# A change to a kernel

A Trainium2 kernel in raw Bass. Each change is traced through the code before it is run; then its result is given, and at the end why.

## The inputs

From the reference program:

~~~python
D_MODEL = 2048
BATCH = 1
SEQ = 256
DEPTH = 1
CTX_LEN = 256
GRID_W = 64
N_DIR = 2
D_MIX = D_MODEL
SSD_WIDTH = D_MIX // 2
GDN_WIDTH = D_MIX - SSD_WIDTH
SSD_HEAD_DIM = 64
SSD_HEADS = SSD_WIDTH // SSD_HEAD_DIM
SSD_GROUPS = 2
SSD_HEADS_PER_GROUP = SSD_HEADS // SSD_GROUPS
SSD_STATE = 128
SSD_CONV_DIM = SSD_WIDTH + 2 * SSD_GROUPS * SSD_STATE
GDN_HEAD_DIM = 128
GDN_HEADS = GDN_WIDTH // GDN_HEAD_DIM
GDN_CONV_DIM = 3 * GDN_WIDTH
CONV_K = 5
CHUNK = 128
EPS = 1e-6
OFF_XBC = D_MIX
OFF_DT = OFF_XBC + SSD_CONV_DIM
OFF_QKV = OFF_DT + N_DIR * SSD_HEADS
OFF_BETA = OFF_QKV + GDN_CONV_DIM
OFF_ALPHA = OFF_BETA + N_DIR * GDN_HEADS
IN_DIM = OFF_ALPHA + N_DIR * GDN_HEADS
DEPTH_2 = 2
ATTN_WIDTH = D_MODEL // 2
CONV_WIDTH = D_MODEL - ATTN_WIDTH
N_HEADS = 8
HEAD_DV = ATTN_WIDTH // N_HEADS
HEAD_DK = HEAD_DV // 2
N_CONV_GROUPS = 8
CONV_K_2 = 3
D_FF = 4 * D_MODEL
NUM_BUCKETS = 32
MAX_DISTANCE = 128
MAX_EXACT = NUM_BUCKETS // 2
Q_BLOCK = 128
NEG = -1e30
def setup_inputs(seed=0):
    out = dict(first_inputs(seed))
    for name, value in second_inputs(seed + 1).items():
        if name != "x":
            out[name + "_2"] = value
    return out
def setup_inputs(seed=0):
    import zlib
    import numpy as np
    out = dict(_drawn_inputs(seed))
    spreads = {}
    factors = {'conv_ssd_b': 4.064,
     'ssd_d': 2.739,
     'gdn_norm_w': 3.864,
     'q_norm_g_2': 7.083,
     'k_norm_g_2': 5.802,
     'lambda_q1_2': 2.673,
     'subln_g_2': 4.763}
    for name, (base, spread) in spreads.items():
        noise = np.random.default_rng([zlib.crc32(name.encode()), seed]).standard_normal(out[name].shape)
        drawn = base * np.exp(spread * noise) if base else spread * noise
        out[name] = jnp.asarray(drawn.astype(out[name].dtype))
    for name, factor in factors.items():
        out[name] = (out[name] * factor).astype(out[name].dtype)
    return out
~~~

## The kernel

This version passes the check below. Parts that the changes do not touch are left out, as marked.

~~~python
import math
import numpy as np
import concourse.bass as bass
from concourse import mybir
from contextlib import ExitStack
F32 = mybir.dt.float32
F32R = mybir.dt.float32r
ACT = mybir.ActivationFunctionType
ALU = mybir.AluOpType
AX = mybir.AxisListType
ds = bass.ds
P = 128
D = 2048
KT = D // P
L = 256
T = 512
C = T // P
ROW = 64
HG = 8
# ... lines 20 to 25 stand in the diff
DK = 64
BUCKETS = 32
# ... lines 28 to 35 stand in the diff
U_WOUT = U_SSD + 2 * TS
# ... lines 37 to 46 stand in the diff
N_CONST = KEEP + (6 + 2 * LEVELS) * P
DIST = 384
# ... lines 49 to 69 left out
    def put(name, k, a):
        at = CONST[name] + k * P
        out[:, at:at + P] = a
# ... lines 73 to 90 left out
def bucket_rows():
# ... lines 92 to 96 left out
    large = exact + (ratio * np.float32(BUCKETS - exact)).astype(np.int32)
# ... lines 98 to 103 stand in the diff
        self.n = c + i * (4 * groups)
        self.raw = c % RAW
        self.turn = c // RAW + i * groups
        self.slot = c % SPL
        self.bank = c % 2
    def ahead(self, k):
        return Unit(self.c + k, self.i, self.groups)
class Chain:
    def __init__(self, eng, sem):
        self.eng, self.sem, self.base, self.n = eng, sem, 0, 0
    def begin(self, i, per, start=0):
        self.before, self.per = self.base + self.n, per
        self.base, self.n = i * per + (self.before - start * per), 0
    def end(self, turns):
        assert self.n == self.per, f"{self.n} counted instructions in a turn, not {self.per}"
        self.base, self.n = self.before + turns * self.per, 0
    def add(self, instruction):
        instruction.then_inc(self.sem, 1)
        self.n += 1
    def wait(self):
        self.eng.wait_ge(self.sem, self.base + self.n)
    def link(self, instruction):
        self.add(instruction)
        self.wait()
def build(nc, stream, x_dram, const_dram, bucket_dram, par_dram, rel_dram, out_dram, scratch):
    ctx = ExitStack()
    with ctx:
        def sem(name):
            return ctx.enter_context(nc.semaphore(name))
        arena = ctx.enter_context(nc.sbuf_tensor("arena", [P, 53200], F32))
        top = {"at": 0}
        def put(name, cols, dt=F32, at=None):
            if at is None:
                at = top["at"]
                top["at"] = at + 4 * cols
            assert at + 4 * cols <= 4 * 53200, (name, at + 4 * cols - 4 * 53200)
            assert at % 32 == 0, (name, at)
            return nc.alloc_sbuf_tensor_at(name, [P, cols], dt, offset=ARENA0 + at)
        ARENA0 = nc.sbuf_base - 4 * 53200
        raw = [put(f"raw{r}", D) for r in range(RAW)]
        w_hi = [put(f"w_hi{s}", D, F32R) for s in range(SPL)]
        w_lo = [put(f"w_lo{s}", D, F32R) for s in range(SPL)]
        a_hi = put("a_hi", KT * T, F32R)
        a_lo = put("a_lo", KT * T, F32R)
        X_RES = top["at"]
# ... lines 149 to 151 left out
        by_dist = put("by_dist", DIST, at=4 * (RAW * D + 2 * SPL * D + 2 * KT * T + 16 + DIST))
        keep = put("keep", KEEP)
# ... lines 154 to 159 stand in the diff
        wk_s = put("wk_s", TS * 80)
        scans = top["at"]
        xr = put("xr", KT * T)
# ... lines 163 to 175 stand in the diff
        top["at"] = scans
        g_pad = [put(f"g_pad{j}", w) for j, w in enumerate((272, 528, 528))]
        g_acc = [put(f"g_acc{j}", w, at=X_RES + 4 * a) for j, (w, a) in enumerate(((264, 0), (520, 264), (520, 784)))]
# ... lines 179 to 204 left out
        s_C = put("s_C", 8 * P)
# ... lines 206 to 211 stand in the diff
        h_lo = put("h_lo", KT * L, F32R)
        mo = put("mo", KT * L, at=shared + 4 * KT * L)
        bias = put("bias", 2 * HEADS * L, at=4 * (RAW * D + 2 * SPL * D + KT * L))
# ... lines 215 to 232 left out
        psum = [ctx.enter_context(nc.psum_tensor(f"bank{k}", [P, 512], F32)) for k in range(8)]
        def K(name, k=0, w=P):
            at = CONST[name] + k * P
            return keep[:, at:at + w] if at < KEEP else masks[:, at - KEEP:at - KEEP + w]
        def par(name, k=0, w=1):
            at = PAR[name][0]
            return pars[:, ds(at + k, w)] if not isinstance(k, int) else pars[:, at + k:at + k + w]
# ... lines 240 to 247 stand in the diff
            vn_mm vn_ready s_mm s_ready o_mm osq_ready oss o_rs head_done bc_pad bc_conv bc_ready b_turned
# ... lines 249 to 254 left out
        S = {n: sem(n) for n in names}
        def split_act(act, u):
            act.wait_ge(raw_ready[u.raw], (u.turn + 1) * 16)
            if u.c >= SPL:
                act.wait_ge(unit_done, u.n - SPL + 1)
            act.copy(w_hi[u.slot][:], raw[u.raw][:]).then_inc(hi_ready, 1)
# ... lines 261 to 277 stand in the diff
            acc = psum[u.bank][:, 0:n]
            first, final = (order[0], order[-1]) if order else (0, KT - 1)
            for k in order or range(*part):
                if comes and k in comes[1]:
                    pe.wait_ge(comes[0], comes[1][k])
                wh, wl = (w[u.slot][:, k * P:(k + 1) * P] for w in (w_hi, w_lo))
                pe.matmul(acc, wh, lo[:, k, 0:n], start=(k == first), stop=False)
                pe.matmul(acc, wl, hi[:, k, 0:n], start=False, stop=False)
                last = pe.matmul(acc, wh, hi[:, k, 0:n], start=False, stop=(k == final))
            if part[1] == KT:
                last.then_inc(unit_done, 1)
        u_hi3, u_lo3 = (a[:].rearrange("p (k t) -> p k t", t=T) for a in (a_hi, a_lo))
        y_hi3, y_lo3 = (a[:, 0:KT * L].rearrange("p (k t) -> p k t", t=L) for a in (a_hi, a_lo))
        h_hi3, h_lo3 = (a[:].rearrange("p (k t) -> p k t", t=L) for a in (h_hi, h_lo))
        def leave(eng, k):
            eng.drain().then_inc(S["left"], 1)
            eng.wait_ge(S["left"], 4 * k)
        def d3(ap, n):
            return ap.rearrange("p (a b) -> p a b", b=n)
# ... lines 297 to 302 left out
        def bc(ap2, n):
            return ap2.unsqueeze(2).broadcast_to([P, ap2.shape[1], n])
# ... lines 305 to 307 left out
        def tiles(eng, g, per, body, own=None):
            if g == 0:
                with eng.Fori(0, 2) as i:
                    if own:
                        own.begin(i, per)
                    for t in range(2):
                        body(i, t, True)
                if own:
                    own.end(2)
            else:
                for t in range(4, TS):
                    body(0, t, t + 1 < TS)
# ... lines 320 to 330 left out
        def _(sp):
# ... lines 332 to 349 stand in the diff
                sp.dma_start(out_dram[q * 512:(q + 1) * 512, :].rearrange("(k p) t -> p k t", p=P),
                             d3(x_res[:, q * 4 * L:(q + 1) * 4 * L], L)).then_inc(S["out_done"], 16)
            sp.wait_ge(S["out_done"], 64)
            sp.wait_ge(S["rel_out"], 32)
        @block.gpsimd
        def _(pool):
            own = Chain(pool, S["pool_own"])
# ... lines 357 to 383 stand in the diff
            with pool.Fori(0, HG) as i:
                pool.wait_ge(S["s_ready"], i * 6 + 1)
                pool.tensor_copy(g_w[:], wk_g[:, ds(i * 48, 48)]).then_inc(S["gw_ready"], 1)
                pool.wait_ge(S["l_ready"], i + 1)
                for level in range(LEVELS):
# ... lines 389 to 392 left out
                    for d in range(2):
                        m = pool.tensor_tensor(d3(g_M[level % 2][:, d * 512:d * 512 + 512], P),
# ... lines 395 to 408 stand in the diff
            for e in range(1 + 2 * LAYERS):
# ... lines 410 to 414 left out
                src, ready, at = (mo, S["mo_ready"], 0) if e == 0 else (x_res, S["sx_upd"], (e - 1) * KT)
# ... lines 416 to 435 left out
        def _(pe):
# ... lines 437 to 447 left out
            pe.wait_ge(S["ld_par"], 32)
# ... lines 449 to 486 stand in the diff
                        unit_mm(pe, Unit(U_GDN + 4 + j, i), u_hi3, u_lo3, T if j in (1, 2) else L, part=(k0, k1))
# ... lines 488 to 531 left out
                for step in range(4):
# ... lines 533 to 549 left out
                    for d in range(2):
# ... lines 551 to 554 left out
                        if step < 3:
                            mm(psum[2 + d][:, 0:P], g_ke[:, b * P:(b + 1) * P], v, start=True, stop=True).then_inc(S["s_mm"], 1)
                        if step >= 2:
                            a = d * 2 + c
                            m = mm(psum[4][:, c * P:(c + 1) * P], v, g_A[:, a * P:(a + 1) * P],
                                   start=False, stop=(step == 3), skip_group_check=True)
                m.then_inc(S["o_mm"], 1)
# ... lines 562 to 573 stand in the diff
            unit_mm(pe, Unit(U_SSD + 1), u_hi3, u_lo3, L)
# ... lines 575 to 581 left out
            for g in range(2):
                def tile(i, t, more):
# ... lines 584 to 598 left out
# ... lines 599 to 604 stand in the diff
                        for c in range(2):
                            o = psum[7][e * 64:e * 64 + 64, c * P:(c + 1) * P]
                            for d in range(2):
# ... lines 608 to 611 left out
                                m = mm(o, s_H[:, s:s + 64], s_C[:, b * P:(b + 1) * P], start=False, stop=(d == 1),
                                       skip_group_check=True)
                    m.then_inc(S["y_mm"], 1)
                tiles(pe, g, 0, tile)
                pe.wait_ge(S["grp_sq"], g + 1)
# ... lines 617 to 623 stand in the diff
            pe.wait_ge(S["turned_ready"], 16)
            for k in range(8):
                if k >= 6:
                    pe.wait_ge(S["flip_read"], k - 5)
                mm(psum[2 + k % 6][:], K("flip"), turned[:, k * 512:(k + 1) * 512], start=True, stop=True).then_inc(S["flip_mm"], 1)
# ... lines 629 to 707 left out
        def _(act):
            own = Chain(act, S["act_own"])
            f = act.activation
            def root(out, in_, tmp, scale, last, bias=None):
                own.link(f(tmp, in_, ACT.Ln, bias=EPS_C, scale=scale))
# ... lines 713 to 761 stand in the diff
                bank = psum[v.bank]
                m = act.copy(rows4(g_pad[j][:, 2:PADW]), d3(bank[:, 0:L], ROW))
                if j:
                    m = act.copy(g_pad[j][:, PADW:PADW + L], bank[:, L:T])
                m.then_inc(S["pad_ready"], 1)
                split_act(act, v.ahead(2))
# ... lines 768 to 774 left out
            def head(i, more):
# ... lines 776 to 819 left out
                f(g_X[:, 0:L], psum[4][:, 0:L], ACT.Square).then_inc(S["osq_ready"], 1)
# ... lines 821 to 828 stand in the diff
            act.preload_act_table_set(LOG_EXP)
            with act.Fori(0, HG - 1) as i:
                own.begin(i, 3)
# ... lines 832 to 838 stand in the diff
                act.wait_ge(unit_done, u.n + 1)
# ... lines 840 to 873 left out
            for g in range(2):
                def tile(i, t, more):
# ... lines 876 to 878 left out
                    f(s_C[:, T:2 * T], psum[4][:], ACT.Exp).then_inc(S["s_exp"], 1)
# ... lines 880 to 883 left out
# ... lines 884 to 890 stand in the diff
            act.dma_start(d3(x_res[:], L), x_dram[:, 0:L].rearrange("(k p) t -> p k t", p=P)).then_inc(S["x_loaded"], 16)
            def projected4(i):
                for j in range(4):
                    u = Unit(U_WOUT + j, i)
                    act.wait_ge(unit_done, u.n + 1)
                    act.copy(mo[:, ds(i * (4 * L) + j * L, L)], psum[u.bank][:, 0:L]).then_inc(S["mo_ready"], 1)
# ... lines 897 to 921 left out
            for l in range(LAYERS):
# ... lines 923 to 987 left out
                for kind, q in MLP_ORDER:
                    def turn_(i, j):
                        u = Unit(c + j, i)
                        if kind == "up":
                            at = (l * FQ + q) * KT + j + 1
                            act.wait_ge(unit_done, u.n + 1)
                            f(hbuf[:, (j % 2) * L:(j % 2) * L + L], psum[u.bank][:, 0:L], ACT.Relu).then_inc(S["relu_ready"], 1)
                            split_act(act, u.ahead(2))
# ... lines 996 to 1004 stand in the diff
            own = Chain(dve, S["dve_own"])
            tt, ts, stt = dve.tensor_tensor, dve.tensor_scalar, dve.scalar_tensor_tensor
            def conv(pad, acc, n, weight):
                own.link(ts(acc[:, 0:n], pad[:, 0:n], weight(0), None, ALU.mult))
                for k in range(1, TAPS):
                    m = stt(acc[:, 0:n], pad[:, k:k + n], weight(k), acc[:, 0:n], ALU.mult, ALU.add)
# ... lines 1011 to 1042 stand in the diff
            dve.wait_ge(S["sm_soft"], 1)
# ... lines 1044 to 1049 stand in the diff
                b = d3(psum[3][:, d * 192:d * 192 + 192], 48)
                dve.tensor_copy(cum3[:, :, d * 16:d * 16 + 16], b[:, :, d * 16:d * 16 + 16])
# ... lines 1052 to 1057 stand in the diff
                return wk_g[:].rearrange("p (h k d c) -> p h k d c", k=6, d=2, c=C)[:, :, kind]
# ... lines 1059 to 1064 left out
            for d in range(2):
# ... lines 1066 to 1068 left out
                tt(head_cols(3)[:, :, d], by_head(tm3[:, :, 64:80])[:, :, d], by_head(exp3[:, :, 32:48])[:, :, d], ALU.mult)
# ... lines 1070 to 1090 stand in the diff
                for d in range(2):
# ... lines 1092 to 1150 left out
                dve.wait_ge(S["o_rs"], i + 1)
# ... lines 1152 to 1166 stand in the diff
                dve.wait_ge(S["bc_pad"], j + 1)
                if j:
                    dve.wait_ge(S["bc_ready"], j)
                conv(s_pad, s_acc, 520 if j < 2 else 262,
                     lambda k: par("conv_ssd", (8 + j) * TAPS + k)).then_inc(S["bc_conv"], 1)
            def conv_tile(i, t):
# ... lines 1173 to 1178 stand in the diff
            for g in range(2):
                def tile(i, t, more):
# ... lines 1181 to 1191 left out
# ... lines 1192 to 1197 stand in the diff
                    for d in range(2):
# ... lines 1199 to 1221 left out
                    dve.wait_ge(S["y_mm"], i * 2 + (t + 1))
# ... lines 1223 to 1234 stand in the diff
                tt(a_lo[:, x], x_res[:, x], a_hi[:, x], ALU.subtract).then_inc(S["y_ready"], 1)
            lam = d3(par("lam", 0, LAYERS * 4 * DK), DK)
            own.link(tt(d3(b_s[:, 0:4 * DK], DK), lam[:, 0:8:2], lam[:, 1:8:2], ALU.mult))
            dve.tensor_reduce(small[:, 16:20], d3(b_s[:, 0:4 * DK], DK), AX.X, ALU.add).then_inc(S["lam_d"], 1)
# ... lines 1239 to 1265 left out
                def low(g):
                    dve.wait_ge(S["h_hi_ready"], e * 8 + g + 1)
                    tt(h_lo[:, g * T:(g + 1) * T], hbuf[:, (g % 2) * T:(g % 2) * T + T], h_hi[:, g * T:(g + 1) * T],
                       ALU.subtract).then_inc(S["h_ready2"], 1)
# ... lines 1270 to 1279 left out
            for l in range(LAYERS):
# ... lines 1281 to 1345 left out
                def add_to_x(i, c, j, signal):
                    u = Unit(c + j, i)
                    dve.wait_ge(unit_done, u.n + 1)
                    x = x_res[:, ds(i * (4 * L) + j * L, L)]
# ... lines 1350 to 1356 stand in the diff
# ... lines 1357 to 1360 left out
                for kind, q in MLP_ORDER:
                    def turn_(i, j):
                        if kind == "up":
# ... lines 1364 to 1367 left out
                            tt(a_lo[:, tile], hbuf[:, (2 + j % 2) * L:(3 + j % 2) * L], a_hi[:, tile], ALU.subtract
# ... lines 1369 to 1375 stand in the diff
def run(eng, turn, last):
    with eng.Fori(0, 3 if last else 4) as i:
        for j in range(4):
            turn(i, j)
    if last:
        for j in range(4):
            turn(3, j)
# ... lines 1383 to 1385 left out
def kernel(**inputs):
# ... lines 1387 to 1397 left out
    z, x, bc = columns(w_in[:, 0:2048]), columns(w_in[:, xbc:xbc + 1024]), columns(w_in[:, xbc + 1024:dt])
# ... lines 1399 to 1413 left out
    stream = np.concatenate(parts)
# ... lines 1415 to 1418 left out
    def par(name, v):
        at, w = PAR[name]
        assert v.shape == (P, w), (name, v.shape)
        pars[:, at:at + w] = v
# ... lines 1423 to 1456 left out
    scratch = [nc.dram_tensor("by_distance", (2 * HEADS, DIST), F32, kind="Internal").ap(),
               nc.dram_tensor("bias_table", (P, 2 * HEADS * L), F32, kind="Internal").ap()]
# ... lines 1459 to 1461 left out
~~~

## The check

Each version is built for the chip and then run in the instruction-level simulator with its race detector on. The run must end, and the outputs must be finite and agree with the reference within bounds. A version can fail by a data race, a semaphore race, a deadlock, NaN or inf, wrong values, a read of memory that it has not written, or a refusal by the build. The simulator fills memory that was never written with NaN and refuses most reads of bytes that still belong to an earlier tile. The race detector takes semaphore waits and drains, with what follows from them, as order. Queue order serves between TensorE's matmuls and transposes, except in the row-tile case below; on another engine it does not order a compute instruction's write after an earlier compute instruction's read, whatever the distance. It also counts as data races, when nothing orders them, two engines on one PSUM bank and 32-partition quadrant, reads included; two matmuls from different row tiles of one tiling mode into one bank and quadrant; and two Pool instructions in which different Q7 cores both read or both write the same 16 partitions, the cores being counted from each operand's start partition. A wait on an engine's compute instruction covers its earlier compute instructions. Most reads of SBUF or PSUM bytes last written under another tensor's name are refused, padding included.

## Change 1, to the kernel above

~~~diff
--- before.py
+++ after.py
@@ -20,6 +20,7 @@
 TS = 8
 TAPS = 5
 EPS = 1e-6
+SMALL_AT = 7776
 BIG = 1e30
 LEVELS = 7
 HEADS = 8
@@ -28,8 +29,9 @@
 LAYERS = 2
 LOG_EXP = "natural_log_exp_and_others"
 FQ = 4
+N_GATE = 16
 U_ADA = 0
-U_SMALL = 48
+U_SMALL = 48 - N_GATE
 U_GDN = U_SMALL + 1
 U_BC = U_GDN + 4 * HG
 U_SSD = U_BC + 4
@@ -37,10 +39,12 @@
 U_LAYER = U_WOUT + KT
 N_IN2 = 6 * HEADS
 N_LAYER = N_IN2 + KT + 2 * FQ * KT
-N_UNITS = U_LAYER + LAYERS * N_LAYER
+N_SEQ = U_LAYER + LAYERS * N_LAYER
+N_UNITS = N_SEQ + N_GATE
 RAW = 4
 SPL = 2
-EARLY = 8
+PAIRS = 4
+GATE_ROW = 32
 CONST = {"ident": 0, "ones": P, "flip": 2 * P, "blk": 3 * P, "sel": 4 * P}
 KEEP = 4 * P + 8
 CONST.update({"tri": KEEP, "pos": KEEP + 2 * P, "neg": KEEP + 4 * P, "level": KEEP + 6 * P})
@@ -98,6 +102,12 @@
     bucket = np.where(n < exact, n, np.minimum(large, BUCKETS - 1))
     bucket = np.where(dist < 0, BUCKETS, bucket)
     return (np.arange(BUCKETS + 1)[:, None] == bucket[None, :]).astype(np.float32)
+def ada_group(g):
+    return g // 2 + (4 if g % 2 == 0 else 0)
+def stream_row(n):
+    if not isinstance(n, int):
+        return n + N_GATE
+    return ada_group(n // 4) * 4 + n % 4 if n < U_SMALL else n + N_GATE
 class Unit:
     def __init__(self, c, i=0, groups=1):
         self.c, self.i, self.groups = c, i, groups
@@ -154,6 +164,7 @@
         pars = put("pars", (N_PAR + 7) // 8 * 8)
         mods = put("mods", 96)
         cols = put("cols", 8)
+        cs = put("cs", 2 * KT)
         shared = top["at"]
         masks = put("masks", N_CONST - KEEP)
         wk_g = put("wk_g", HG * 48)
@@ -163,13 +174,12 @@
         xsq = put("xsq", 2 * T)
         rs1 = put("rs1", T)
         ln1 = put("ln1", T)
-        mrow = put("mrow", 512)
-        cs = put("cs", 2 * KT)
+        mrow = [put(f"mrow{k}", 512, at=X_RES + 4 * (1536 + 512 * k)) for k in range(2)]
         c4 = put("c4", 4 * KT, F32R)
         coef = put("coef", 2 * KT)
-        top["at"] = scans
-        sm = put("sm", T)
-        sm_e = put("sm_e", T)
+        sm = put("sm", T, at=X_RES + 4 * 3072)
+        sm_e = put("sm_e", T, at=X_RES + 4 * 3584)
+        top["at"] = scans + 4 * SMALL_AT
         tm = put("tm", C * P)
         gcum, gtot, gend, gexp, gdec = (put(n, C * 48) for n in ("gcum", "gtot", "gend", "gexp", "gdec"))
         gmul = put("gmul", 8)
@@ -206,6 +216,8 @@
         s_H = put("s_H", 6 * P)
         s_y = put("s_y", L)
         s_r = put("s_r", L)
+        gate_raw = [put("gate_raw0", 1024, at=shared + 4 * 6 * P), put("gate_raw1", 1024)]
+        gate_acc = put("gate_acc", 512, at=shared + 4 * (6 * P + 1024))
         top["at"] = shared
         h_hi = put("h_hi", KT * L, F32R)
         turned = put("turned", KT * L, at=shared)
@@ -240,8 +252,11 @@
         IDENT, ONES = K("ident"), K("ones")
         EPS_C, QS_C, ONE_C, ZERO_C = (cols[:, k:k + 1] for k in range(4))
         raw_ready = [sem(f"raw_ready{r}") for r in range(RAW)]
+        ld_x = [sem(f"ld_x{r}") for r in range(4)]
+        gate_in = [sem(f"gate_in{r}") for r in range(2)]
         hi_ready, lo_ready, unit_done = sem("hi_ready"), sem("lo_ready"), sem("unit_done")
-        names = """ld_par ld_x ld_masks ld_rel half_hi cols_set c_silu c_ready sq1 x_sq x_sq_used ss1 rs1_ready xr_ready
+        names = """ld_par ld_masks ld_rel cols_set c_silu c_ready sq0 sq0_used x_sq x_sq_used ss1 rs1_ready coef_set shift_set
+            gate_used gate_mm
             mrow_ready ada_cols u_f32 u_hi u_ready sm_lin sm_soft sm_mul sm_beta sm_turned tm_ready sm_sums
             sm_cum sm_exp left pads_set pad_ready conv_done gw_ready g_rows g_ss sq_ready gr_ready kn_ready gram
             dpre dexp tok_used l_ready aq_ready m_ready x_mm xp_ready first_ut uu_mm ut_ready nw_mm nw_ready
@@ -261,17 +276,6 @@
         def split_dve(dve, u):
             dve.wait_ge(hi_ready, u.n + 1)
             dve.tensor_tensor(w_lo[u.slot][:], raw[u.raw][:], w_hi[u.slot][:], ALU.subtract).then_inc(lo_ready, 1)
-        def split_act_halves(act, u):
-            act.wait_ge(raw_ready[u.raw], (u.turn + 1) * 16)
-            if u.c >= SPL:
-                act.wait_ge(unit_done, u.n - SPL + 1)
-            act.copy(w_hi[u.slot][:, 0:D // 2], raw[u.raw][:, 0:D // 2]).then_inc(S["half_hi"], 1)
-            act.copy(w_hi[u.slot][:, D // 2:D], raw[u.raw][:, D // 2:D]).then_inc(hi_ready, 1)
-        def split_dve_halves(dve, u):
-            for half, ready in ((slice(0, D // 2), S["half_hi"]), (slice(D // 2, D), hi_ready)):
-                dve.wait_ge(ready, u.n + 1)
-                m = dve.tensor_tensor(w_lo[u.slot][:, half], raw[u.raw][:, half], w_hi[u.slot][:, half], ALU.subtract)
-            m.then_inc(lo_ready, 1)
         def unit_mm(pe, u, hi, lo, n, comes=None, order=None, part=(0, KT)):
             if part[0] == 0:
                 pe.wait_ge(lo_ready, u.n + 1)
@@ -332,18 +336,18 @@
             def load(n, r, wait):
                 if wait is not None:
                     sp.wait_ge(lo_ready, wait)
-                sp.dma_start(raw[r][:], stream[ds(n, 1) if not isinstance(n, int) else slice(n, n + 1)]
+                at = stream_row(n)
+                sp.dma_start(raw[r][:], stream[ds(at, 1) if not isinstance(at, int) else slice(at, at + 1)]
                              .rearrange("a p m -> p (a m)")).then_inc(raw_ready[r], 16)
-            for n in range(RAW):
-                load(n, n, None)
-            for r in range(RAW):
-                load(RAW + r, r, r + 1)
+            for r in range(4):
                 sp.dma_start(d3(xr[:, r * 4 * T:(r + 1) * 4 * T], T),
-                             x_dram[r * 512:(r + 1) * 512, :].rearrange("(k p) t -> p k t", p=P)).then_inc(S["ld_x"], 16)
-            with sp.Fori(2, N_UNITS // RAW) as i:
+                             x_dram[r * 512:(r + 1) * 512, :].rearrange("(k p) t -> p k t", p=P)).then_inc(ld_x[r], 16)
+            for n in range(U_SMALL + RAW):
+                load(n, n % RAW, n - RAW + 1 if n >= RAW else None)
+            with sp.Fori(U_SMALL // RAW + 1, N_SEQ // RAW) as i:
                 for r in range(RAW):
                     load(i * RAW + r, r, i * RAW + (r - RAW + 1))
-            for n in range(N_UNITS // RAW * RAW, N_UNITS):
+            for n in range(N_SEQ // RAW * RAW, N_SEQ):
                 load(n, n % RAW, n - RAW + 1)
             for q in range(4):
                 sp.wait_ge(S["x_final"], 4 * (q + 1))
@@ -357,27 +361,14 @@
             pool.dma_start(relb[0:BUCKETS, :], rel_dram).then_inc(S["ld_rel"], 16)
             pool.dma_start(onehot[0:BUCKETS + 1, :], bucket_dram).then_inc(S["ld_rel"], 16)
             pool.memset(relb[BUCKETS:BUCKETS + 1, :], -BIG).then_inc(S["rel_set"], 1)
-            pool.dma_start(masks[:], const_dram[:, KEEP:N_CONST]).then_inc(S["ld_masks"], 16)
             pool.wait_ge(S["rel_set"], 1)
             pool.memset(EPS_C, EPS)
             pool.memset(QS_C, -0.5 * math.log(HG * 16))
             pool.memset(ONE_C, 1.0)
             pool.memset(ZERO_C, 0.0).then_inc(S["cols_set"], 1)
-            own.add(pool.memset(xsq[:, T:2 * T], 0.0))
-            pool.wait_ge(S["ld_x"], 64)
-            with pool.Fori(0, KT) as i:
-                own.begin(i, 2)
-                x = xr[:, ds(i * T, T)]
-                own.link(pool.tensor_tensor(xsq[:, 0:T], x, x, ALU.mult))
-                own.link(pool.tensor_tensor(xsq[:, T:2 * T], xsq[:, T:2 * T], xsq[:, 0:T], ALU.add))
-            own.end(KT)
-            pool.tensor_copy(xsq[:, 0:T], xsq[:, T:2 * T]).then_inc(S["sq1"], 1)
-            pool.wait_ge(S["rs1_ready"], 1)
-            with pool.Fori(0, KT) as i:
-                x = xr[:, ds(i * T, T)]
-                pool.tensor_tensor(x, x, rs1[:], ALU.mult).then_inc(S["xr_ready"], 1)
-            leave(pool, 1)
-            leave(pool, 2)
+            pool.wait_ge(S["ss1"], 1)
+            pool.dma_start(masks[:], const_dram[:, KEEP:N_CONST]).then_inc(S["ld_masks"], 16)
+            pool.wait_ge(S["u_ready"], KT)
             for j in range(3):
                 last = pool.memset(g_pad[j][:], 0.0)
             last.then_inc(S["pads_set"], 1)
@@ -395,14 +386,23 @@
                                                d3(g_L[:, d * 512:d * 512 + 512], P),
                                                over(K("level", d * LEVELS + level), 4), ALU.mult)
                     m.then_inc(S["m_ready"], 1)
-            leave(pool, 3)
+            leave(pool, 1)
             pool.memset(s_pad[:], 0.0).then_inc(S["pads_set"], 1)
+            def gate_load(i, t, h):
+                row = i * 4 + (GATE_ROW + t * 2 + h // 2)
+                src = stream[ds(row, 1) if not isinstance(row, int) else slice(row, row + 1), :,
+                             (h % 2) * 1024:(h % 2 + 1) * 1024]
+                pool.dma_start(gate_raw[h % 2][:], src.rearrange("a p m -> p (a m)")).then_inc(gate_in[h % 2], 16)
             for g in range(2):
                 def columns_of(i, t, more):
                     pool.wait_ge(S["h_ready"], i * 2 + (t + 1))
                     pool.tensor_copy(s_w[:], wk_s[:, ds(i * 160 + t * 80, 80)]).then_inc(S["sw_ready"], 1)
+                    for h in range(4):
+                        if not (isinstance(i, int) and t < 4) and not (t == 0 and h < 2):
+                            pool.wait_ge(S["gate_used"], i * 8 + (t * 4 + h - 1))
+                        gate_load(i, t, h)
                 tiles(pool, g, 0, columns_of)
-            leave(pool, 4)
+            leave(pool, 2)
             pool.wait_ge(S["rel_out"], 16)
             pool.dma_start(d3(turned[:], L), bass.AP(scratch[0].tensor, 0, [[1, P], [DIST, 2 * HEADS], [1, L]])
                            ).then_inc(S["turned_ready"], 16)
@@ -449,38 +449,46 @@
             pe.wait_ge(S["ld_rel"], 32)
             pe.wait_ge(S["rel_set"], 1)
             mm(psum[5][0:16, 0:DIST], relb[0:BUCKETS + 1, :], onehot[0:BUCKETS + 1, :], start=True, stop=True).then_inc(S["rel_mm"], 1)
+            for k in range(KT):
+                pe.wait_ge(S["sq0"], k + 1)
+                m = mm(psum[4][:], ONES, xsq[:, (k % 2) * T:(k % 2 + 1) * T], start=(k == 0), stop=(k == KT - 1))
+                m.then_inc(S["sq0_used" if k < KT - 1 else "ss1"], 1)
             pe.wait_ge(S["c_ready"], 1)
-            def modulation(i):
+            def to_columns(g):
+                pe.wait_ge(S["mrow_ready"], g + 1)
+                for j in range(4):
+                    at = ada_group(g) * 8 + j * 2
+                    m = mm(psum[3][:, at:at + 2], mrow[g % 2][0:4, j * P:(j + 1) * P], K("sel", 0, 2)[0:4, :],
+                           start=True, stop=True)
+                m.then_inc(S["ada_cols"], 1)
+            for g in range(2 * PAIRS):
                 for q in range(4):
-                    u = Unit(q, i)
+                    u = Unit(4 * g + q)
                     for w, ready in ((w_hi, hi_ready), (w_lo, lo_ready)):
                         pe.wait_ge(ready, u.n + 1)
                         for k in range(4):
-                            m = mm(psum[2][0:4, :], c4[:, (q * 4 + k) * 4:(q * 4 + k) * 4 + 4], w[u.slot][:, k * 512:(k + 1) * 512],
+                            m = mm(psum[6 + g % 2][0:4, :], c4[:, (q * 4 + k) * 4:(q * 4 + k) * 4 + 4],
+                                   w[u.slot][:, k * 512:(k + 1) * 512],
                                    start=(q + k == 0 and w is w_hi), stop=(q * 4 + k == 15 and w is w_lo))
                     m.then_inc(unit_done, 1)
-                pe.wait_ge(S["mrow_ready"], i + 1)
-                for j in range(4):
-                    m = mm(psum[3][:, ds(i * 8 + j * 2, 2)], mrow[0:4, j * P:(j + 1) * P], K("sel", 0, 2)[0:4, :],
-                           start=True, stop=True)
-                m.then_inc(S["ada_cols"], 1)
-            with pe.Fori(0, EARLY) as i:
-                modulation(i)
-            pe.wait_ge(S["sq1"], 1)
-            mm(psum[4][:], ONES, xsq[:, 0:T], start=True, stop=True).then_inc(S["ss1"], 1)
-            with pe.Fori(EARLY, 12) as i:
-                modulation(i)
+                    if q == 2 and g:
+                        to_columns(g - 1)
+            to_columns(2 * PAIRS - 1)
+            def first_unit(j):
+                unit_mm(pe, Unit(U_GDN + j), u_hi3, u_lo3, T if j in (1, 2) else L)
             unit_mm(pe, Unit(U_SMALL), u_hi3, u_lo3, T, comes=(S["u_ready"], {k: k + 1 for k in range(KT)}))
-            leave(pe, 1)
+            first_unit(0)
             pe.wait_ge(S["sm_beta"], 1)
             turn(2, [sm_e[:, c * P:(c + 1) * P] for c in range(C)]).then_inc(S["sm_turned"], 1)
+            first_unit(1)
             pe.wait_ge(S["tm_ready"], 1)
             pe.wait_ge(S["ld_masks"], 16)
             log = d3(tm[:], P)[:, :, 0:48]
             for d in range(2):
                 mm(d3(psum[3][:, d * 192:d * 192 + 192], 48), K("tri", d), log, start=True, stop=True)
             mm(d3(psum[4][:, 0:192], 48), ONES, log, start=True, stop=True).then_inc(S["sm_sums"], 1)
-            leave(pe, 2)
+            first_unit(2)
+            first_unit(3)
             def head(i, more):
                 def ahead(j, k0, k1):
                     if more:
@@ -562,12 +570,10 @@
                 pe.wait_ge(S["osq_ready"], i + 1)
                 mm(psum[5][:, 0:L], ONES, g_X[:, 0:L], start=True, stop=True).then_inc(S["oss"], 1)
                 ahead(3, 14, KT)
-            for j in range(4):
-                unit_mm(pe, Unit(U_GDN + j), u_hi3, u_lo3, T if j in (1, 2) else L)
             with pe.Fori(0, HG - 1) as i:
                 head(i, True)
             head(HG - 1, False)
-            leave(pe, 3)
+            leave(pe, 1)
             for j in range(4):
                 unit_mm(pe, Unit(U_BC + j), u_hi3, u_lo3, T if j < 2 else L)
             unit_mm(pe, Unit(U_SSD), u_hi3, u_lo3, T)
@@ -599,6 +605,13 @@
                     m.then_inc(S["st_mm"], 1)
                     if more:
                         unit_mm(pe, nxt.ahead(1), u_hi3, u_lo3, L)
+                    if t % 2:
+                        pe.wait_ge(S["gate_used"], i * 8 + (t * 4 + 4))
+                        for j in range(4):
+                            at = L + 4 * (t // 2) + j
+                            m = mm(psum[7][:, ds(i * 4 + at, 1)] if not isinstance(i, int) else psum[7][:, at:at + 1],
+                                   gate_acc[:, j * P:(j + 1) * P], ONES[:, 0:1], start=True, stop=True, skip_group_check=True)
+                        m.then_inc(S["gate_mm"], 1)
                     pe.wait_ge(S["s_mc_ready"], i * 2 + (t + 1))
                     pe.wait_ge(S["h_ready"], i * 2 + (t + 2))
                     for e in range(2):
@@ -617,7 +630,7 @@
                 for k in range(4):
                     m = mm(psum[7][:, 0:L], ONES, s_M[:, k * L:(k + 1) * L], start=(k == 0), stop=(k == 3))
                 m.then_inc(S["grp_ss"], 1)
-            leave(pe, 4)
+            leave(pe, 2)
             quarters = (S["y_ready"], {4 * q: q + 1 for q in range(4)})
             for j in range(4):
                 unit_mm(pe, Unit(U_WOUT + j), y_hi3, y_lo3, L, None if j else quarters)
@@ -713,49 +726,6 @@
                 f(out, tmp, ACT.Exp, bias=ZERO_C if bias is None else bias, scale=-0.5).then_inc(S[last], 1)
             act.dma_start(keep[:], const_dram[:, 0:KEEP]).then_inc(S["ld_par"], 16)
             act.dma_start(pars[:, 0:N_PAR], par_dram).then_inc(S["ld_par"], 16)
-            act.wait_ge(S["ld_par"], 32)
-            act.wait_ge(S["cols_set"], 1)
-            own.link(f(cs[:], par("c", 0, 2 * KT), ACT.Silu))
-            act.copy(d3(c4[:], 4)[:, :, 0:2], d3(cs[:], 2)).then_inc(S["c_silu"], 1)
-            split_act_halves(act, Unit(0))
-            split_act_halves(act, Unit(1))
-            act.preload_act_table_set(LOG_EXP)
-            act.wait_ge(S["rel_copy"], 1)
-            act.dma_start(scratch[0], by_dist[0:16, :]).then_inc(S["rel_out"], 16)
-            def modulation(i):
-                for q in range(4):
-                    u = Unit(q, i)
-                    act.wait_ge(unit_done, u.n + 1)
-                    if q == 3:
-                        act.copy(mrow[0:4, :], psum[2][0:4, :]).then_inc(S["mrow_ready"], 1)
-                    split_act_halves(act, u.ahead(2))
-            with act.Fori(0, EARLY) as i:
-                modulation(i)
-            act.wait_ge(S["ss1"], 1)
-            root(rs1[:], psum[4][:], ln1[:], 1.0 / D, "rs1_ready")
-            with act.Fori(EARLY, 12) as i:
-                modulation(i)
-            for k in range(KT):
-                act.wait_ge(S["u_f32"], k + 1)
-                act.copy(a_hi[:, k * T:(k + 1) * T], xr[:, k * T:(k + 1) * T]).then_inc(S["u_hi"], 1)
-            leave(act, 1)
-            act.wait_ge(S["sm_lin"], 1)
-            own.link(f(sm_e[:], sm[:], ACT.Abs))
-            own.link(f(sm_e[:], sm_e[:], ACT.Exp, scale=-1.0))
-            f(gmul[:, 0:1], par("a_log"), ACT.Exp)
-            f(sm_e[:], sm_e[:], ACT.Ln, bias=ONE_C).then_inc(S["sm_soft"], 1)
-            split_act(act, Unit(U_SMALL + 2))
-            act.wait_ge(S["sm_mul"], 1)
-            f(sm_e[64:96, :], sm[64:96, :], ACT.Exp, scale=-1.0).then_inc(S["sm_beta"], 1)
-            act.wait_ge(S["sm_turned"], 1)
-            act.copy(tm[:], psum[2][:]).then_inc(S["tm_ready"], 1)
-            act.wait_ge(S["sm_cum"], 1)
-            f(gexp[:], gcum[:], ACT.Exp)
-            f(gdec[:], gtot[:], ACT.Exp)
-            f(gend[:], gend[:], ACT.Exp).then_inc(S["sm_exp"], 1)
-            leave(act, 2)
-            act.wait_ge(S["pads_set"], 1)
-            act.wait_ge(S["rel_out"], 16)
             def padded(u, j):
                 v = u.ahead(j)
                 act.wait_ge(unit_done, v.n + 1)
@@ -821,8 +791,61 @@
                 act.preload_act_table_set(LOG_EXP)
                 act.wait_ge(S["oss"], i + 1)
                 root(g_M[0][:, L:2 * L], psum[5][:, 0:L], g_M[0][:, 0:L], 1.0 / P, "o_rs")
-            for j in range(3):
-                padded(Unit(U_GDN), j)
+            act.wait_ge(S["cols_set"], 1)
+            for k in range(KT):
+                if k % 4 == 0:
+                    act.wait_ge(ld_x[k // 4], 16)
+                if k >= 2:
+                    act.wait_ge(S["sq0_used"], k - 1)
+                f(xsq[:, (k % 2) * T:(k % 2 + 1) * T], xr[:, k * T:(k + 1) * T], ACT.Square).then_inc(S["sq0"], 1)
+            act.wait_ge(S["ld_par"], 32)
+            own.link(f(cs[:], par("c", 0, 2 * KT), ACT.Silu))
+            act.copy(d3(c4[:], 4)[:, :, 0:2], d3(cs[:], 2)).then_inc(S["c_silu"], 1)
+            split_act(act, Unit(0))
+            split_act(act, Unit(1))
+            act.preload_act_table_set(LOG_EXP)
+            act.wait_ge(S["ss1"], 1)
+            root(rs1[:], psum[4][:], ln1[:], 1.0 / D, "rs1_ready")
+            act.wait_ge(S["rel_copy"], 1)
+            act.dma_start(scratch[0], by_dist[0:16, :]).then_inc(S["rel_out"], 16)
+            def modulation_row(g):
+                act.wait_ge(unit_done, 4 * g + 4)
+                act.copy(mrow[g % 2][0:4, :], psum[6 + g % 2][0:4, :]).then_inc(S["mrow_ready"], 1)
+            def high(k):
+                act.wait_ge(S["u_f32"], k + 1)
+                act.wait_ge(S["shift_set"], k // 4 + 1)
+                for v in range(2):
+                    x = slice(k * T + v * L, k * T + (v + 1) * L)
+                    m = f(a_hi[:, x], xr[:, x], ACT.Identity, bias=mods[:, 2 * k + v:2 * k + v + 1])
+                m.then_inc(S["u_hi"], 1)
+            for n in range(2, U_SMALL + 2):
+                split_act(act, Unit(n))
+                if n % 4 == 1 and n > 4:
+                    modulation_row(n // 4 - 1)
+                k = (n - 12) // 8 * 4 + n % 4
+                if n >= 12 and n % 8 >= 4:
+                    high(k)
+            for k in range(KT - 4, KT):
+                high(k)
+            act.wait_ge(S["sm_lin"], 1)
+            split_act(act, Unit(U_SMALL + 2))
+            own.link(f(sm_e[:], sm[:], ACT.Abs))
+            own.link(f(sm_e[:], sm_e[:], ACT.Exp, scale=-1.0))
+            f(gmul[:, 0:1], par("a_log"), ACT.Exp)
+            f(sm_e[:], sm_e[:], ACT.Ln, bias=ONE_C).then_inc(S["sm_soft"], 1)
+            act.wait_ge(S["sm_mul"], 1)
+            f(sm_e[64:96, :], sm[64:96, :], ACT.Exp, scale=-1.0).then_inc(S["sm_beta"], 1)
+            act.wait_ge(S["pads_set"], 1)
+            act.wait_ge(S["rel_out"], 16)
+            padded(Unit(U_GDN), 0)
+            act.wait_ge(S["sm_turned"], 1)
+            act.copy(tm[:], psum[2][:]).then_inc(S["tm_ready"], 1)
+            padded(Unit(U_GDN), 1)
+            act.wait_ge(S["sm_cum"], 1)
+            f(gexp[:], gcum[:], ACT.Exp)
+            f(gdec[:], gtot[:], ACT.Exp)
+            f(gend[:], gend[:], ACT.Exp).then_inc(S["sm_exp"], 1)
+            padded(Unit(U_GDN), 2)
             for j in range(3):
                 m = silu(0, 0, j)
             own.link(m)
@@ -832,7 +855,7 @@
                 head(i, True)
             own.end(HG - 1)
             head(HG - 1, False)
-            leave(act, 3)
+            leave(act, 1)
             act.wait_ge(S["pads_set"], 2)
             for j in range(4):
                 u = Unit(U_BC + j)
@@ -884,7 +907,7 @@
                 f(s_M[:], x_res[:, g * 4 * L:(g + 1) * 4 * L], ACT.Square).then_inc(S["grp_sq"], 1)
                 act.wait_ge(S["grp_ss"], g + 1)
                 root(s_y[:], psum[7][:, 0:L], s_r[:], 1.0 / 512, "grp_rs")
-            leave(act, 4)
+            leave(act, 2)
             for q in range(4):
                 act.copy(a_hi[:, q * 1024:(q + 1) * 1024], x_res[:, q * 1024:(q + 1) * 1024]).then_inc(S["y_hi"], 1)
             act.wait_ge(S["y_ready"], 4)
@@ -996,9 +1019,9 @@
                             act.wait_ge(S["sq_relu"], i * 4 + at)
                             tile = i * (4 * L) + ((q % 2) * KT + j) * L
                             act.copy(a_hi[:, ds(tile, L)], hbuf[:, (2 + j % 2) * L:(3 + j % 2) * L]).then_inc(S["hi_relu"], 1)
-                        elif not isinstance(i, int) or u.c + i * 4 + 2 < N_UNITS:
+                        elif not isinstance(i, int) or u.c + i * 4 + 2 < N_SEQ:
                             split_act(act, u.ahead(2))
-                    run(act, turn_, c + KT == N_UNITS)
+                    run(act, turn_, c + KT == N_SEQ)
                     c += KT
         @block.vector
         def _(dve):
@@ -1011,32 +1034,55 @@
                     if k < TAPS - 1:
                         own.link(m)
                 return m
+            def conv_head(i, h, j):
+                dve.wait_ge(S["pad_ready"], i * 3 + (h * 3 + j + 1))
+                conv(g_pad[j], g_acc[j], 520 if j else 262,
+                     lambda k: par("conv_gdn", i * TAPS + ((j * HG + h) * TAPS + k))).then_inc(S["conv_done"], 1)
             dve.wait_ge(S["c_silu"], 1)
             tt(d3(c4[:], 4)[:, :, 2:4], d3(cs[:], 2), d3(c4[:], 4)[:, :, 0:2], ALU.subtract).then_inc(S["c_ready"], 1)
             dve.wait_ge(S["rel_mm"], 1)
             dve.tensor_copy(by_dist[0:16, :], psum[5][0:16, 0:DIST]).then_inc(S["rel_copy"], 1)
-            split_dve_halves(dve, Unit(0))
-            split_dve_halves(dve, Unit(1))
-            with dve.Fori(0, 12) as i:
-                for q in range(4):
-                    split_dve_halves(dve, Unit(q + 2, i))
-            dve.wait_ge(S["ada_cols"], 12)
-            dve.wait_ge(S["xr_ready"], KT)
-            own.link(tt(d3(mods[:], 2), d3(psum[3][:, 0:96], 2), bc(par("b_ada", 0, 48), 2), ALU.add))
-            own.link(stt(d3(coef[:], 2), d3(mods[:, 32:64], 2), 1.0, bc(par("pre", 0, KT), 2), ALU.add, ALU.mult))
+            split_dve(dve, Unit(0))
+            split_dve(dve, Unit(1))
+            def coefs(p):
+                dve.wait_ge(S["ada_cols"], 2 * p + 1)
+                x = slice(32 + 8 * p, 40 + 8 * p)
+                own.link(tt(d3(mods[:, x], 2), d3(psum[3][:, x], 2), bc(par("b_ada", 16 + 4 * p, 4), 2), ALU.add))
+                own.link(stt(d3(coef[:, 8 * p:8 * p + 8], 2), d3(mods[:, x], 2), 1.0, bc(par("pre", 4 * p, 4), 2),
+                             ALU.add, ALU.mult))
+            def shifts(p):
+                dve.wait_ge(S["ada_cols"], 2 * p + 2)
+                x = slice(8 * p, 8 * p + 8)
+                tt(d3(mods[:, x], 2), d3(psum[3][:, x], 2), bc(par("b_ada", 4 * p, 4), 2), ALU.add).then_inc(S["shift_set"], 1)
+                dve.wait_ge(S["shift_set"], p + 1)
+            def scaled(k):
+                for v in range(2):
+                    x = xr[:, k * T + v * L:k * T + (v + 1) * L]
+                    m = stt(x, x, coef[:, 2 * k + v:2 * k + v + 1], rs1[:, v * L:(v + 1) * L], ALU.mult, ALU.mult)
+                m.then_inc(S["u_f32"], 1)
             def low(k):
                 dve.wait_ge(S["u_hi"], k + 1)
-                tt(a_lo[:, k * T:(k + 1) * T], xr[:, k * T:(k + 1) * T], a_hi[:, k * T:(k + 1) * T],
-                   ALU.subtract).then_inc(S["u_ready"], 1)
-            for k in range(KT):
                 for v in range(2):
-                    x = xr[:, k * T + v * L:k * T + (v + 1) * L]
-                    m = ts(x, x, coef[:, 2 * k + v:2 * k + v + 1], mods[:, 2 * k + v:2 * k + v + 1], ALU.mult, ALU.add)
-                m.then_inc(S["u_f32"], 1)
-                if k:
-                    low(k - 1)
-            low(KT - 1)
-            leave(dve, 1)
+                    x = slice(k * T + v * L, k * T + (v + 1) * L)
+                    m = stt(a_lo[:, x], xr[:, x], mods[:, 2 * k + v:2 * k + v + 1], a_hi[:, x], ALU.add, ALU.subtract)
+                m.then_inc(S["u_ready"], 1)
+            for n in range(2, U_SMALL + 2):
+                split_dve(dve, Unit(n))
+                if n == 7:
+                    dve.wait_ge(S["rs1_ready"], 1)
+                if n % 8 == 7:
+                    coefs(n // 8)
+                if n % 8 == 3 and n > 8:
+                    shifts(n // 8 - 1)
+                if n >= 8 and n % 8 < 4 and n < U_SMALL:
+                    scaled((n // 8 - 1) * 4 + n % 8)
+                if n >= 13 and (n - 13) % 8 < 4 and n < U_SMALL:
+                    low((n - 13) // 8 * 4 + (n - 13) % 8)
+            for k in range(KT - 4, KT):
+                scaled(k)
+            shifts(PAIRS - 1)
+            for k in range(KT - 4, KT):
+                low(k)
             dve.wait_ge(unit_done, U_SMALL + 1)
             ts(sm[:], psum[0][:], par("sign"), par("dt_bias"), ALU.mult, ALU.add).then_inc(S["sm_lin"], 1)
             split_dve(dve, Unit(U_SMALL + 2))
@@ -1044,6 +1090,9 @@
             own.add(stt(sm[:], sm[:], 0.0, sm_e[:], ALU.max, ALU.add))
             own.link(tt(gmul[:, 1:2], gmul[:, 0:1], par("mul"), ALU.mult))
             ts(sm_e[:], sm[:], gmul[:, 1:2], None, ALU.mult).then_inc(S["sm_mul"], 1)
+            dve.wait_ge(S["ld_masks"], 16)
+            split_dve(dve, Unit(U_GDN + 2))
+            conv_head(0, 0, 0)
             dve.wait_ge(S["sm_sums"], 1)
             cum3, tot3, end3, exp3, dec3 = (d3(a[:], 48) for a in (gcum, gtot, gend, gexp, gdec))
             for d in range(2):
@@ -1052,6 +1101,8 @@
                 own.add(dve.tensor_copy(cum3[:, :, 32 + d * 8:40 + d * 8], b[:, :, 32 + d * 8:40 + d * 8]))
             own.link(dve.tensor_copy(gtot[:], psum[4][:, 0:192]))
             tt(gend[:], gtot[:], gcum[:], ALU.subtract).then_inc(S["sm_cum"], 1)
+            split_dve(dve, Unit(U_GDN + 3))
+            conv_head(0, 0, 1)
             dve.wait_ge(S["sm_exp"], 1)
             tm3 = d3(tm[:], P)
             def head_cols(kind, k=0):
@@ -1070,21 +1121,15 @@
                 for kind, a in ((0, tm3[:, :, 0:32]), (1, cum3[:, :, 0:32]), (2, tm3[:, :, 96:128]), (4, dec3[:, :, 0:32])):
                     dve.tensor_copy(tile_cols(kind, d), by_tile(a, d))
                 tt(tile_cols(3, d), by_tile(tm3[:, :, 96:128], d), by_tile(end3[:, :, 0:32], d), ALU.mult)
-            leave(dve, 2)
             dve.memset(g_S[:, 0:P], 0.0).then_inc(S["head_done"], 1)
             dve.memset(g_S[:, P:2 * P], 0.0).then_inc(S["tile_done"], 1)
             dve.memset(g_vn[:, 0:P], 0.0).then_inc(S["s_ready"], 1)
             dve.memset(g_vn[:, P:2 * P], 0.0).then_inc(S["h_ready"], 1)
-            dve.wait_ge(S["ld_masks"], 16)
             def col(kind, d, c):
                 k = kind * 8 + d * 4 + c
                 return g_w[:, k:k + 1]
             def cols4(kind, d):
                 return g_w[:, kind * 8 + d * 4:kind * 8 + d * 4 + 4]
-            def conv_head(i, h, j):
-                dve.wait_ge(S["pad_ready"], i * 3 + (h * 3 + j + 1))
-                conv(g_pad[j], g_acc[j], 520 if j else 262,
-                     lambda k: par("conv_gdn", i * TAPS + ((j * HG + h) * TAPS + k))).then_inc(S["conv_done"], 1)
             def head(i, more):
                 u = Unit(U_GDN, i)
                 dve.wait_ge(S["g_rows"], i + 1)
@@ -1152,15 +1197,14 @@
                 own.link(stt(g_vn[:], psum[4][:, 0:L], par("gdn_norm"), g_M[0][:, L:2 * L], ALU.mult, ALU.mult))
                 z = x_res[:, ds(i * L + HG * L, L)]
                 tt(z, z, g_vn[:], ALU.mult).then_inc(S["head_done"], 1)
-            for j in range(3):
-                split_dve(dve, Unit(U_GDN + j + 2))
-                conv_head(0, 0, j)
+            split_dve(dve, Unit(U_GDN + 4))
+            conv_head(0, 0, 2)
             with dve.Fori(0, HG - 1) as i:
                 own.begin(i, 13)
                 head(i, True)
             own.end(HG - 1)
             head(HG - 1, False)
-            leave(dve, 3)
+            leave(dve, 1)
             dve.wait_ge(S["pads_set"], 2)
             for j in range(4):
                 split_dve(dve, Unit(U_BC + j + 2))
@@ -1173,6 +1217,20 @@
                 dve.wait_ge(S["sx_pad"], i * 2 + (t + 1))
                 conv(s_pad, s_acc, 520, lambda k: par("conv_ssd", i * (2 * TAPS) + (t * TAPS + k))).then_inc(S["sx_conv"], 1)
                 split_dve(dve, Unit(U_SSD + 2 * t + 2, i))
+            def gate_sums(i, t):
+                for h in range(4):
+                    dve.wait_ge(gate_in[h % 2], i * 64 + 16 * (2 * t + h // 2 + 1))
+                    for k in range(2):
+                        kt = (t % 2) * 8 + h * 2 + k
+                        w, c = gate_raw[h % 2][:, k * 512:(k + 1) * 512], cs[:, 2 * kt:2 * kt + 1]
+                        if kt == 0:
+                            m = ts(gate_acc[:], w, c, None, ALU.mult)
+                        else:
+                            m = stt(gate_acc[:], w, c, gate_acc[:], ALU.mult, ALU.add)
+                        if k == 0:
+                            own.link(m)
+                    m.then_inc(S["gate_used"], 1)
+                    dve.wait_ge(S["gate_used"], i * 8 + (4 * t + h + 1))
             dve.wait_ge(S["bc_ready"], 4)
             conv_tile(0, 0)
             dve.wait_ge(S["bc_tok"], 1)
@@ -1192,6 +1250,7 @@
                     for d in range(2):
                         m = tt(d3(s_de[:, d * T:(d + 1) * T], 64), d3(psum[2][:], 64), bc(s_w[:, 48 + d * 8:56 + d * 8], 64), ALU.mult)
                     m.then_inc(S["s_de_ready"], 1)
+                    gate_sums(i, t)
                     for d in range(2):
                         tt(d3(s_dt[:, d * L:(d + 1) * L], 64), d3(psum[2][:, 0:L], 64), bc(s_w[:, 32 + d * 8:36 + d * 8], 64), ALU.mult)
                     dve.wait_ge(S["st_mm"], i * 2 + (t + 1))
@@ -1223,12 +1282,14 @@
                     own.link(stt(s_y[:], s_x[t % 2][:, 0:L], par("skip", i * 2 + t), psum[7][:, 0:L], ALU.mult, ALU.add))
                     z = x_res[:, ds(i * (2 * L) + t * L, L)]
                     tt(z, z, s_y[:], ALU.mult).then_inc(S["tile_done"], 1)
-                tiles(dve, g, 2 * 11, tile, own)
+                tiles(dve, g, 2 * 15, tile, own)
                 dve.wait_ge(S["grp_rs"], g + 1)
                 for k in range(4):
                     x = x_res[:, (g * 4 + k) * L:(g * 4 + k + 1) * L]
                     stt(x, x, par("ssd_norm", g * 4 + k), s_y[:], ALU.mult, ALU.mult)
-            leave(dve, 4)
+            dve.wait_ge(S["gate_mm"], 4)
+            tt(mods[:, 64:96:2], psum[7][:, L:L + KT], par("b_ada", 32, KT), ALU.add)
+            leave(dve, 2)
             for q in range(4):
                 dve.wait_ge(S["y_hi"], q + 1)
                 x = slice(q * 1024, (q + 1) * 1024)
@@ -1350,7 +1411,7 @@
                     m = tt(x, x, psum[u.bank][:, 0:L], ALU.add)
                     if signal:
                         m.then_inc(S[signal], 1)
-                    if not isinstance(i, int) or u.c + i * 4 + 2 < N_UNITS:
+                    if not isinstance(i, int) or u.c + i * 4 + 2 < N_SEQ:
                         split_dve(dve, u.ahead(2))
                 with dve.Fori(0, KT // 4) as i:
                     for j in range(4):
@@ -1369,7 +1430,7 @@
                                ).then_inc(S["mlp_ready"], 1)
                         else:
                             add_to_x(i, c, j, None if q < 3 else "sx_upd" if l + 1 < LAYERS else "x_final")
-                    run(dve, turn_, c + KT == N_UNITS)
+                    run(dve, turn_, c + KT == N_SEQ)
                     c += KT
 def lam_init(l):
     return 0.8 - 0.6 * math.exp(-0.3 * l)
~~~

### Trace

1. The diff, hunk by hunk.
 - Constants: SMALL_AT=7776, N_GATE=16, so U_SMALL=32, U_GDN=33, U_BC=65, U_SSD=69, U_WOUT=85, U_LAYER=101, N_SEQ=485. PAIRS=4.
 - `ada_group`/`stream_row` reorder the 32 shift and scale rows. Later units move by 16 rows.
 - Buffers: `cs` moves up. `mrow` becomes two tiles at x_res columns 1536 and 2048, `sm`/`sm_e` go to 3072 and 3584, and the `tm` family starts at scans+7776. `gate_raw` and `gate_acc` are added.
 - Semaphores: `ld_x` becomes four. `gate_in`, `sq0`, `sq0_used`, `coef_set`, `shift_set`, `gate_used`, `gate_mm` are added. The half-splits go.
 - SP: x loads come first, then 36 static loads, then a Fori from 9.
 - Pool: squares and the rs1 multiply go; `gate_load` comes in.
 - PE: squares into bank 4, modulation into banks 6 and 7, columns into bank 3, GDN units interleaved, gate matmuls into bank 7.
 - ACT: squares, `high(k)`, padding interleaved.
 - DVE: `coefs`, `shifts`, `scaled`, `low`, `gate_sums`; `leave` renumbered from four to two.

2. SP and the stream. For n=0..3 the rows are `ada_group(0)*4+n` = 16..19 (scale); n=4..7 give rows 0..3 (shift). Row 48 is n=32. Static loads cover n=0..35, the Fori 36..483, and the tail loads 484. Each from n=4 on waits `lo_ready` n-3, so the raw slot is free. The count agrees with `raw_ready[u.raw], (u.turn + 1) * 16`.

3. Squares. Is xsq overwritten too early? ACT square k (k>=2) waits `sq0_used` k-1, which matmul k-2 raises. At k=15 it waits 14, from matmul 13. Matmul 15 raises `ss1`. Closed by `act.wait_ge(S["sq0_used"], k - 1)`.

4. Modulation. PE writes bank 6+g%2. ACT reads group g at n=4g+5 after `unit_done` 4g+4. Group 2 rewrites bank 6 only after hi_ready 9, and the split of unit 8 follows ACT's n=5 copy, so that order holds. `to_columns(g-1)` runs after unit 4g+2. DVE `coefs(0)` at n=7 waits `ada_cols` 1, given after unit 6. `shifts(0)` at n=11 waits 2, given after unit 10. Does bank 3 collide? `to_columns(1)` follows lo_ready 11, which DVE raises at n=10, after its n=7 read. No collision there.

5. `scaled` on DVE: the condition is `n >= 8 and n % 8 < 4 and n < U_SMALL`, with k=(n//8-1)*4+n%8. n=8..11 give k=0..3, n=16..19 give 4..7, n=24..27 give 8..11. The guard keeps n=32,33 from repeating 12 and 13, and the tail does 12..15. All sixteen occur once.

6. `high` on ACT: n=12..15 give 0..3, n=20..23 give 4..7, n=28..31 give 8..11, and the tail gives 12..15. n=32,33 have n%8 of 0 and 1. So `u_hi` reaches 16, provided DVE runs on. `high(0)` at n=12 needs `u_f32` 1 (DVE n=8) and `shift_set` 1 (n=11), neither of which needs ACT's n=13. No cycle.

7. `low` on DVE: the condition is `n >= 13 and (n - 13) % 8 < 4 and n < U_SMALL`, with k=(n-13)//8*4+(n-13)%8.
 - n=13,14,15,16 give k=0,1,2,3.
 - n=21,22,23,24 give k=4,5,6,7.
 - n=29,30,31 give k=8,9,10.
 - n=32: (32-13)=19, 19%8=3, k=2*4+3=11. But U_SMALL is 48-16=32, so `n < U_SMALL` is false.
 - n=33: 20%8=4, excluded anyway.
 The tail `for k in range(KT - 4, KT): low(k)` covers 12..15. Is k=11 done elsewhere? No other printed call of `low` exists in this part, and the only increment of `u_ready` is in that function: `m.then_inc(S["u_ready"], 1)`. Thus `low(11)` is never issued.

8. Consequence. `u_ready` gets 11+4=15 increments. PE runs `unit_mm(pe, Unit(U_SMALL), ..., comes=(S["u_ready"], {k: k + 1 ...}))`; at k=15 it waits for 16. The increment by `low(12)` brings the value to 12, so at k=11 the matmul would already pass with a_lo columns 11*512..12*512 not written, unless the wait came first. In time order PE can issue k=11 after `low(12)`, and that operand, `lo[:, 11, 0:n]`, is a read of never-written a_lo bytes.

9. Which comes first? The matmul at k=11 waits `u_ready` 12. DVE reaches 12 with `low(12)`, after which PE reads a_lo tile 11. Its bytes belong to `a_lo`, and no printed line before this writes them: `a_lo` is first written by `low`. So the PE instruction at k=11, `pe.matmul(acc, wh, lo[:, k, 0:n], ...)`, takes unwritten bytes: NaN-filled, read before the hang at k=15. This corrects step 8's ordering: the unwritten read precedes the stall by four k steps, on every schedule. Whether the simulator stops at that read or carries NaN in PSUM until the stall decides the label. The stall at 16 is unavoidable if the run continues; pool's `pool.wait_ge(S["u_ready"], KT)` hangs too.

10. Remaining places. `gate_load` skips its wait for t=0, h<2 even when i=1; there `h_ready` 3 stands in, since DVE issues `gate_sums(0,1)` before the `st_mm` wait that precedes tile 1's state update. The line raising `h_ready` is left out. `gate_in` counts 32 per tile per slot, matching `i * 64 + 16 * (2 * t + h // 2 + 1)`. Gate matmuls use start=True on bank 7 before the tile's y group; bits are cleared, not data, as the Trainium skill's PSUM page states, so earlier gate columns stay. Bank 7's previous reader is DVE, ordered through `gate_used`.

11. Interleaved GDN start: unit 34 enters bank 0 after lo_ready 35, which DVE raises after its `sm_lin` read of bank 0. Unit 35 enters bank 1 after ACT's `padded` copy. No cycle appears. What SMALL_AT overlaps among the left-out GDN tiles cannot be judged.

12. Forecast. The missing `low(11)` is certain on every schedule. It leaves `u_ready` at 15 with PE, Pool and then ACT and DVE waiting for ever, after PE has passed a tile of a_lo that nothing wrote. A hang is the surest visible end, since a wait total that can never be reached stops the run; the unwritten read is the close second. The version is expected to fail by deadlock.

Verdict before the run: it deadlocks (chance of passing: 3 in 100).

### Result

The version failed with a data race.

~~~text
PsumBankConflict: PSUM bank conflict (core 0): PE WRITE(bank3) and the earlier DVE READ(bank3) both use PSUM bank 3, partitions 0-31, and nothing orders them: the earlier instruction is DVE instruction #88 and engine PE is only synchronized with DVE instructions through #87.
Prior Instruction I-13275 : DVE TensorTensor wait:S[ada_cols]>=7 out=[dt.float32@mods_65_set+56:[[96, 128], [1, 8]]] in=[dt.float32@bank3_set+56:[[512, 128], [1, 8]], dt.float32@pars_64_set+60:[[960, 128], [1, 4], [0, 2]]] op=AluOpType.add  update:S[dve_own]++1
Current Instruction I-1243 :  PE Matmult wait:S[mrow_ready]>=8 out=[dt.float32@bank3_set+24:[[512, 128], [1, 2]]] in=[dt.float32@keep_63_set+512:[[520, 4], [1, 2]], dt.float32@mrow1_76_set:[[512, 4], [1, 128]]] start_tensor_calc=True stop_tensor_calc=True tile_size=(32, 128) tile_position=(0, 0) 
~~~

## Trying a fix

The message pairs `coefs(3)`, the DVE read at `ada_cols>=7`, with `to_columns(7)`, the PE write at `mrow_ready>=8`, both in bank 3. Inside the loop, `to_columns(g - 1)` follows unit 4g+2, whose `lo_ready` wait covers the previous bank read. The added `to_columns(2 * PAIRS - 1)` follows unit 31 instead: `lo_ready` 32 comes from DVE's split at n=31, just before `coefs(3)`. ACT's `mrow_ready` 8 does not cover that read either. PE needs a wait on something DVE raises after it; `lo_ready` 33, from n=32, needs no new count. Steps 7 and 8 also hold: the added guard `n < U_SMALL` drops `low(11)`, so `u_ready` stops at 15. The loop must issue it at n=32.

~~~diff
--- before.py
+++ after.py
@@ -474,4 +474,5 @@
                     if q == 2 and g:
                         to_columns(g - 1)
+            pe.wait_ge(lo_ready, U_SMALL + 1)
             to_columns(2 * PAIRS - 1)
             def first_unit(j):
@@ -1077,5 +1078,5 @@
                 if n >= 8 and n % 8 < 4 and n < U_SMALL:
                     scaled((n // 8 - 1) * 4 + n % 8)
-                if n >= 13 and (n - 13) % 8 < 4 and n < U_SMALL:
+                if n >= 13 and (n - 13) % 8 < 4:
                     low((n - 13) // 8 * 4 + (n - 13) % 8)
             for k in range(KT - 4, KT):
~~~

`lo_ready` 33 follows both linked instructions of `coefs(3)`, so the last column write is ordered. No cycle arises: the split of unit 32 needs `unit_done` 31, and `coefs(3)` needs `ada_cols` 7, both already supplied by PE. At n=32 `low(11)` waits for `u_hi` 12, given at ACT n=31; n=33 still issues none, so `u_ready` totals 16. The main risk is a later overlap or ordering fault in the left-out GDN and SSD lines. Chance of passing: 82 in 100.

The patched version passed the check.

The run confirms that both edits together pass; neither was tested alone, and the patched version was not run on a chip. The patch cures both faults: PE's wait for `lo_ready` 33 orders its last column write after `coefs(3)`, and n=32 now issues `low(11)`. It gives up the overlap of that write with DVE's split of unit 32, whose completion PE needs for its next unit anyway. For the lines that are left out, the passing run is the only evidence.

## Why change 1 failed

The rule comes from the check's statement: two engines on one PSUM bank and quadrant need an order, even at disjoint columns. Before the change DVE read the modulation columns once, after `ada_cols` 12, when PE had written them all; reading them group by group removed that protection.

The second fault has its own rule: each count that a wait names needs an increment, and that increment must follow the data it stands for. With one tile skipped, a later tile's increment fills its count.

A chip would be harmed if the bank accesses overlap in time: the Trainium skill's PSUM page says a TensorE write against a VectorE read in one bank and quadrant raises `PSUM_COLLISION` and mostly gives the reader wrong data. Whether they would overlap on a chip was not tried.

The trace in hindsight. Step 4 stopped too early. What it says of `to_columns(1)` and the n=7 read holds, but it examined that trip alone and never the last one. Running the last trip, the call after the loop, would have shown the missing order.

Steps 7 to 9 hold and name a real second fault. The patched version does not have it, since it drops `n < U_SMALL` from the condition of `low`. The first run ended earlier, so the hang and the unwritten read were never seen in a run.

Step 12 ranked the hang first, although step 9 put the unwritten read before it. Both come after `to_columns(7)`, which PE issues before the `U_SMALL` unit.

To carry over. When a pipelined producer writes a PSUM bank that another engine still reads at other columns, check the last call after the loop separately: the wait that ordered the earlier trips may lie in the next trip, which the last one lacks.
